# A change to a kernel

A Trainium2 kernel in Tile for eight cores. Each change is traced through the code before it is run; then its result is given, and at the end why.

## The inputs

From the reference program:

~~~python
D_MODEL = 1024
BATCH = 1
SEQ = 256
DEPTH = 1
SB_HEADS = 8
SB_HEAD_DIM = 64
SB_WIDTH = SB_HEADS * SB_HEAD_DIM
DIFF_HEADS = 4
DIFF_HEAD_DIM = 64
DIFF_V_DIM = 2 * DIFF_HEAD_DIM
DIFF_QK_WIDTH = DIFF_HEADS * 2 * DIFF_HEAD_DIM
DIFF_V_WIDTH = DIFF_HEADS * DIFF_V_DIM
N_BRANCHES = 2
IN_WIDTH = 3 * SB_WIDTH + 2 * DIFF_QK_WIDTH + DIFF_V_WIDTH + N_BRANCHES * D_MODEL
Q_BLOCK = 128
N_EXPERTS = 32
TOP_K = 4
D_EXPERT = D_MODEL
SWIGLU_LIMIT = 7.0
SWIGLU_ALPHA = 1.702
RMS_EPS = 1e-6
N_MOD = 6
kernel_name = 'hybrid_sb_diffattn_moe_block'
_drawn_inputs = setup_float32
def setup_float32(seed: int = 0) -> dict:
    key = jax.random.key(0)
    ks = jax.random.split(key, 24)
    D = D_MODEL
    L = DEPTH
    def nrm(k, shape, std):
        return jax.random.normal(k, shape, jnp.float32) * std
    return {
        'x': nrm(ks[0], (BATCH, SEQ, D), 1.0),
        'c': nrm(ks[1], (BATCH, D), 1.0),
        'w_mod': nrm(ks[2], (L, D, N_MOD * D), 0.5 * D ** -0.5),
        'b_mod': nrm(ks[3], (L, N_MOD * D), 0.01),
        'g_pre_mix': 1.0 + nrm(ks[4], (L, D), 0.05),
        'g_post_mix': 1.0 + nrm(ks[5], (L, D), 0.05),
        'w_in': nrm(ks[6], (L, D, IN_WIDTH), D ** -0.5),
        'lambda_q1': nrm(ks[7], (L, DIFF_HEAD_DIM), 0.1),
        'lambda_k1': nrm(ks[8], (L, DIFF_HEAD_DIM), 0.1),
        'lambda_q2': nrm(ks[9], (L, DIFF_HEAD_DIM), 0.1),
        'lambda_k2': nrm(ks[10], (L, DIFF_HEAD_DIM), 0.1),
        'g_subln': 1.0 + nrm(ks[11], (L, DIFF_V_DIM), 0.05),
        'w_branch_sb': nrm(ks[12], (L, SB_WIDTH, D), SB_WIDTH ** -0.5),
        'w_branch_diff': nrm(ks[13], (L, DIFF_V_WIDTH, D), DIFF_V_WIDTH ** -0.5),
        'w_out': nrm(ks[14], (L, D, D), D ** -0.5),
        'g_pre_ffn': 1.0 + nrm(ks[15], (L, D), 0.05),
        'g_post_ffn': 1.0 + nrm(ks[16], (L, D), 0.05),
        'w_router': nrm(ks[17], (L, D, N_EXPERTS), D ** -0.5),
        'b_router': nrm(ks[18], (L, N_EXPERTS), 0.01),
        'w_gate_up': nrm(ks[19], (L, N_EXPERTS, D, 2 * D_EXPERT), D ** -0.5),
        'b_gate_up': nrm(ks[20], (L, N_EXPERTS, 2 * D_EXPERT), 0.01),
        'w_down': nrm(ks[21], (L, N_EXPERTS, D_EXPERT, D), D_EXPERT ** -0.5),
        'b_down': nrm(ks[22], (L, N_EXPERTS, D), 0.01),
    }
def setup_float32(seed=0):
    import zlib
    import numpy as np
    out = dict(_drawn_inputs(seed))
    spreads = {}
    factors = {'lambda_k1': 200.0,
     'lambda_q2': 8.0,
     'lambda_k2': 8.0,
     'g_post_ffn': 4.062,
     'b_router': 2.814,
     'b_gate_up': 8.0,
     'b_down': 8.0,
     'lambda_q1': 64.0}
    for name, (base, spread) in spreads.items():
        noise = np.random.default_rng([zlib.crc32(name.encode()), seed]).standard_normal(out[name].shape)
        drawn = base * np.exp(spread * noise) if base else spread * noise
        out[name] = __import__('jax').numpy.asarray(drawn.astype(out[name].dtype))
    for name, factor in factors.items():
        out[name] = (out[name] * factor).astype(out[name].dtype)
    return out
def setup_inputs():
    return {k: jnp.asarray(v).astype(jnp.bfloat16) for k, v in setup_float32(0).items()}
~~~

## The kernel

This version passes the check below.

~~~python
import math
from contextlib import ExitStack
import concourse.bass as bass
from concourse import mybir
BF = mybir.dt.bfloat16
F32 = mybir.dt.float32
F16 = mybir.dt.float16
I32 = mybir.dt.int32
ACTF = mybir.ActivationFunctionType
ALU = mybir.AluOpType
AX = mybir.AxisListType
ET = mybir.EngineType
AXES = ("core_a", "core_b", "hbm")
GROUPS = [list(range(8))]
NEG = -1.0e30
EPS = 1e-6
LAM_INIT = 0.8 - 0.6 * math.exp(-0.3 * 0)
OUTSTANDING = 4
C = 96
def input_shard_spec():
    return {
        "w_mod": (None, None, AXES),
        "w_branch_sb": (None, None, AXES),
        "w_branch_diff": (None, None, AXES),
        "w_out": (None, AXES, None),
        "w_gate_up": (None, AXES, None, None),
        "b_gate_up": (None, AXES, None),
        "w_down": (None, AXES, None, None),
        "b_down": (None, AXES, None),
    }
def kernel(tc, ins, outs):
    with ExitStack() as st:
        _body(tc, ins, outs[0], st)
def _body(tc, ins, out, st):
    nc = tc.nc
    v, s, g, pe, sy = nc.vector, nc.scalar, nc.gpsimd, nc.tensor, nc.sync
    pid = nc.partition_id(engines=[ET.SP, ET.DVE, ET.Pool])
    hd = pid // 2
    qb = pid % 2
    wp = st.enter_context(tc.sbuf_pool(name="weights", bufs=3))
    cp = st.enter_context(tc.sbuf_pool(name="const", bufs=1))
    early_cm = tc.sbuf_pool(name="early", bufs=1)
    ep = early_cm.__enter__()
    early1_cm = tc.sbuf_pool(name="early1", bufs=1)
    ep1 = early1_cm.__enter__()
    psa_cm = tc.psum_pool(name="psa", bufs=1)
    pa = psa_cm.__enter__()
    def ps(name, dtype=F32, shape=(128, 512)):
        return pa.tile(list(shape), dtype, name=name, tag="ps", bufs=6)
    modall = ep.tile([128, 8, 6], F32, name="modall")
    yall = cp.tile([128, 8, 256], F16, name="yall")
    mixr = cp.tile([128, 8, 256], F16, name="mixr")
    h2all = cp.tile([128, 4, 2, 256], F16, name="h2all")
    comb = cp.tile([128, 2, 32], F32, name="comb")
    finr = mixr
    outall = yall[:].bitcast(BF)
    x1 = cp.tile([128, 256], F32, name="x1")
    cc = st.enter_context(tc.collective(
        replica_groups=GROUPS, sems=13,
        shared_outs=[t[:] for t in (modall, yall, mixr, h2all, comb)]))
    st.enter_context(tc.manual_schedule())
    def xchg(i, dst, src, **kw):
        inc = cc.remote_dma_broadcast_einops(dst, src, remote_sem=cc.sems[i], **kw)
        cc.wait_inc(cc.sems[i], inc, acquire=[dst])
    A2A = dict(rearrange="R (S a) j c -> S (R a) j c", sizes=dict(a=16))
    GAT = dict(repeat="R (j a) c -> S (R a) j c", sizes=dict(a=16))
    hist = []
    def stream(dst, src, n=1.0):
        d = sy.dma_start(out=dst, in_=src)
        left, i = OUTSTANDING - n, len(hist) - 1
        while i >= 0 and left - hist[i][1] > -1e-6:
            left -= hist[i][1]
            i -= 1
        if i >= 0:
            tc.add_manual_dep(
                d.ins, hist[i][0].ins.name,
                mybir.DependencyInfo(mybir.DependencyClass.Sync, mybir.DependencyReason.DATA),
                reason="weight stream depth")
        hist.append((d, n))
    crow = ep1.tile([8, 128], BF, name="crow")
    s.dma_start(out=crow[:], in_=ins["c"][0].rearrange("(k p) -> k p", p=128))
    s.preload_act_table_set("natural_log_exp_and_others")
    xt = ep1.tile([128, 2, 1024], BF, name="xt")
    wm = ep1.tile([128, 8, 768], BF, name="wm")
    xv = ins["x"][0].rearrange("(b p) d -> p b d", p=128)
    wmv = ins["w_mod"][0].rearrange("(k p) f -> p k f", p=128)
    wi = ins["w_in"][0].rearrange("(k p) f -> p k f", p=128)
    stream(xt[:, 0, :], xv[:, 0, :])
    stream(xt[:, 1, :], xv[:, 1, :])
    for i in range(4):
        stream(wm[:, 2 * i:2 * i + 2, :], wmv[:, 2 * i:2 * i + 2, :])
    wqk = ep.tile([128, 8, 128], BF, name="wqk")
    wqd = ep.tile([128, 8, 128], BF, name="wqd")
    wkd = ep.tile([128, 8, 128], BF, name="wkd")
    wv = ep.tile([128, 8, 192], BF, name="wv")
    wgt = ep.tile([128, 8, 256], BF, name="wgt")
    stream(wqd[:], wi[:, :, bass.ds(hd * 128 + 1536, 128)])
    stream(wkd[:], wi[:, :, bass.ds(hd * 128 + 2048, 128)])
    stream(wqk[:, :, 0:64], wi[:, :, bass.ds(pid * 64, 64)])
    stream(wqk[:, :, 64:128], wi[:, :, bass.ds(pid * 64 + 512, 64)])
    stream(wv[:, :, 0:64], wi[:, :, bass.ds(pid * 64 + 1024, 64)])
    stream(wv[:, :, 64:192], wi[:, :, bass.ds(hd * 128 + 2560, 128)])
    stream(wgt[:, :, 0:128], wi[:, :, bass.ds(pid * 128 + 3072, 128)])
    stream(wgt[:, :, 128:256], wi[:, :, bass.ds(pid * 128 + 4096, 128)])
    xown = ep.tile([128, 256], BF, name="xown")
    wbs = ep.tile([128, 8, 128], BF, name="wbs")
    stream(wbs[0:64], ins["w_branch_sb"][0].rearrange("(h p) f -> p h f", p=64))
    wbd = ep.tile([128, 4, 128], BF, name="wbd")
    stream(wbd[:], ins["w_branch_diff"][0].rearrange("(h p) f -> p h f", p=128))
    wo = ep.tile([128, 1024], BF, name="wo")
    stream(wo[:], ins["w_out"][0])
    gus, dns = [], []
    def load_gate_up(e):
        gu = wp.tile([128, 2, 8, 1024], BF, name="gu")
        src = ins["w_gate_up"][0, e].rearrange("(k p) (t h f) -> p h k t f", p=128, t=2, h=2)
        for h in range(2):
            for k in range(8):
                stream(gu[:, h, k, :].rearrange("p (t f) -> p t f", t=2), src[:, h, k])
        gus.append(gu)
    def load_down(e, pieces=()):
        dn = wp.tile([128, 8, 1024], BF, name="dn")
        sd = ins["w_down"][0, e].rearrange("(k p) f -> p k f", p=128)
        if pieces:
            for c, n, ks in pieces:
                k = 0
                for w in ks:
                    stream(dn[:, k:k + w, c:c + n], sd[:, k:k + w, c:c + n], w * n / 1024)
                    k += w
        else:
            for k in range(8):
                stream(dn[:, k, :], sd[:, k, :])
        dns.append(dn)
    load_gate_up(0)
    load_down(0)
    load_gate_up(1)
    load_gate_up(2)
    kmp = ep.tile([128, 256], F32, name="kmp")
    kidx = cp.tile([128, 3 * C], F16, name="kidx")
    pidx = ep1.tile([128, 2], I32, name="pidx")
    fidx = x1[:, 128:256].bitcast(I32)
    g.iota(kmp[:], [[1, 256]], base=0, channel_multiplier=-1, allow_small_or_imprecise_dtypes=True)
    g.iota(kidx[:], [[1, 3 * C]], base=1, channel_multiplier=0, allow_small_or_imprecise_dtypes=True)
    g.iota(pidx[:], [[0, 2]], base=0, channel_multiplier=1)
    g.iota(fidx, [[1, 128]], base=0, channel_multiplier=0)
    rows = ep1.tile([80, 128], BF, name="rows")
    rs = 0
    for nm, n in (("g_pre_mix", 8), ("g_post_mix", 8), ("g_pre_ffn", 8), ("g_post_ffn", 8), ("b_mod", 48)):
        g.dma_start(out=rows[rs:rs + n, :], in_=ins[nm][0].rearrange("(k p) -> k p", p=128))
        rs += n
    brow = ep.tile([64, 128], BF, name="brow")
    lamv = ep.tile([1, 4, 64], BF, name="lamv")
    gsub = ep.tile([1, 128], BF, name="gsub")
    wr = ep.tile([128, 8, 32], BF, name="wr")
    brt = ep.tile([32, 32], BF, name="brt")
    for i, nm in enumerate(("lambda_q1", "lambda_q2", "lambda_k1", "lambda_k2")):
        g.dma_start(out=lamv[:, i, :], in_=ins[nm][:, :])
    g.dma_start(out=gsub[:], in_=ins["g_subln"][:, :])
    g.dma_start(out=brow[:], in_=ins["b_gate_up"][0].rearrange("e (m p) -> (e m) p", p=128))
    id16 = cp.tile([128, 128], F16, name="id16")
    idbf = ep.tile([128, 128], BF, name="idbf")
    id32 = cp.tile([128, 128], F32, name="id32")
    k128 = kmp[:, 0:128]
    stab = ep1.tile([128, 16], F32, name="stab")
    for i in range(8):
        v.memset(stab[:, i:i + 1], 2.0 ** (-2.0 * (i // 2 + 1)))
        v.memset(stab[:, 8 + i:9 + i], 128.0 * (i % 2))
    nones = ep.tile([128, 128], F16, name="nones")
    v.memset(nones[:], -1.0)
    place = cp.tile([128, 48], F16, name="place")
    v.memset(place[:], 0.0)
    ones16 = cp.tile([128, 128], F16, name="ones16")
    v.memset(ones16[:], 1.0)
    gs8 = ep.tile([128, 128], F32, name="gs8")
    v.memset(gs8[0:1, :], 1.0)
    v.tensor_scalar(idbf[:], k128, 0.0, None, ALU.is_equal)
    v.tensor_scalar(id16[:], k128, 0.0, None, ALU.is_equal)
    v.tensor_scalar(id32[:], k128, 0.0, None, ALU.is_equal)
    sl = ep.tile([128, 2], F32, name="sl")
    v.tensor_copy(sl[:, 0:1], stab[:, bass.ds(pid, 1)])
    v.tensor_copy(sl[:, 1:2], stab[:, bass.ds(pid + 8, 1)])
    hT = ep.tile([128, 8, 256], F16, name="hT")
    ss = ep.tile([128, 2], F32, name="ss")
    rx = ep.tile([128, 2], F32, name="rx")
    epst = cp.tile([128, 1], F32, name="epst")
    v.memset(epst[:], EPS)
    xn = xt[:].bitcast(F16)
    pxt0 = pa.tile([128, 4, 2, 128], F16, name="pxt0", tag="big0", bufs=1)
    pxt1 = pa.tile([128, 4, 2, 128], F16, name="pxt1", tag="big1", bufs=1)
    pxt = [pxt0, pxt1]
    def rstd(dst, mean):
        s.activation(dst, mean, ACTF.Ln, bias=epst[:])
        s.activation(dst, dst, ACTF.Exp, scale=-0.5)
    pcr = ps("pcr", BF, (128, 8))
    pe.transpose(pcr[:], crow[:], idbf[0:8, 0:8])
    ca = ep1.tile([128, 8], F32, name="ca")
    cv = ep1.tile([128, 8], F32, name="cv")
    ca16 = ep1.tile([128, 8, 2], F16, name="ca16")
    v.tensor_copy(cv[:], pcr[:])
    s.activation(ca[:], cv[:], ACTF.Exp, scale=-1.0)
    jk = hT[:].rearrange("p k t -> p (k t)")
    s.activation(jk[:, 0:1024], xt[:, 0, :], ACTF.Square, scale=1.0 / 32, accum_out=ss[:, 0:1])
    v.tensor_scalar(ca[:], ca[:], 1.0, None, ALU.add)
    v.reciprocal(ca[:], ca[:])
    v.tensor_tensor(ca[:], ca[:], cv[:], ALU.mult)
    v.tensor_copy(ca16[:, :, 0], ca[:])
    v.tensor_tensor(ca16[:, :, 1], ca[:], ca16[:, :, 0], ALU.subtract)
    v.scalar_tensor_tensor(jk[:, 1024:2048], xt[:, 1, :], 1.0 / 1024, xt[:, 1, :], ALU.mult, ALU.mult, accum_out=ss[:, 1:2])
    rstd(rx[:, 0:1], ss[:, 0:1])
    v.tensor_scalar(xn[:, 0, :], xt[:, 0, :], rx[:, 0:1], None, ALU.mult)
    rstd(rx[:, 1:2], ss[:, 1:2])
    v.tensor_scalar(xn[:, 1, :], xt[:, 1, :], rx[:, 1:2], None, ALU.mult)
    for b in range(2):
        for k in range(8):
            pe.transpose(pxt[k % 2][:, k // 2, b, :], xn[:, b, 128 * k:128 * k + 128], id16[:])
    ntri = ep.tile([128, 128], F16, name="ntri")
    v.tensor_scalar(ntri[:], k128, 0.0, -1.0, ALU.is_le, ALU.mult)
    smask = ep.tile([128, 128], BF, name="smask")
    v.tensor_scalar(smask[:], k128, 0.0, NEG, ALU.is_le, ALU.mult)
    tri = cp.tile([128, 128], F16, name="tri")
    v.tensor_scalar(tri[:], k128, 0.0, None, ALU.is_ge)
    v.tensor_scalar(kmp[:], kmp[:], sl[:, 1:2], NEG, ALU.is_gt, ALU.mult)
    dbias = ep.tile([128, 256], BF, name="dbias")
    v.scalar_tensor_tensor(dbias[:], kidx[:, 0:256], sl[:, 0:1], kmp[:], ALU.mult, ALU.add)
    v.tensor_scalar(pidx[:, 0:1], pidx[:, 0:1], 31, None, ALU.bitwise_and)
    v.tensor_scalar(pidx[:, 1:2], pidx[:, 1:2], 15, None, ALU.bitwise_and)
    v.tensor_scalar(fidx, fidx, 31, None, ALU.bitwise_and)
    pmod = ps("pmod", F32, (128, 6, 2))
    for k in range(8):
        for m in range(6):
            pe.matmul(pmod[:, m, :], wm[:, k, 128 * m:128 * m + 128], ca16[:, k, :],
                      start=(k == 0 and m == 0), stop=(k == 7), skip_group_check=True)
    modmine = ep1.tile([128, 6], F32, name="modmine")
    v.tensor_reduce(modmine[:], pmod[:], AX.X, ALU.add)
    xchg(0, modall[:], modmine[:], repeat="R p f -> S p R f")
    xov = ins["x"][0].rearrange("(b t) d -> b t d", b=2)
    for q in range(4):
        g.dma_start(out=xown[32 * q:32 * q + 32, :], in_=xov[:, bass.ds(pid * 16, 16), 256 * q:256 * q + 256])
    g.dma_start(out=wr[:], in_=ins["w_router"][0].rearrange("(k p) e -> p k e", p=128))
    g.dma_start(out=brt[:], in_=ins["b_router"][:, :].to_broadcast([32, 32]))
    bdn = cp.tile([C + 4, 1024], BF, name="bdn")
    g.dma_start(out=bdn[C:C + 4, :], in_=ins["b_down"][0])
    prow = ps("prow", BF, (128, 80))
    pe.transpose(prow[:, 0:80], rows[:], idbf[0:80, 0:80])
    warm = ps("warm")
    for i in range(36):
        pe.matmul(warm[:, 0:128], nones[:], nones[:], start=True, stop=True)
    vecs = cp.tile([128, 80], F32, name="vecs")
    v.tensor_copy(vecs[:], prow[:, 0:80])
    pm = ep.tile([128, 2], F32, name="pm")
    bones = cp.tile([128, 128], F32, name="bones")
    g.tensor_copy(pm[:], pidx[:])
    g.tensor_copy(bones[:], fidx)
    iota16 = kidx[:, 0:C]
    modf = cp.tile([128, 48], F32, name="modf")
    v.tensor_tensor(modf[:], modall[:].rearrange("p r f -> p (r f)"), vecs[:, 32:80], ALU.add)
    a1 = ep.tile([128, 8], F32, name="a1")
    v.scalar_tensor_tensor(a1[:], modf[:, 8:16], 1.0, vecs[:, 0:8], ALU.add, ALU.mult)
    for k in range(8):
        o = hT[:, k, :].rearrange("p (b t) -> p b t", b=2)
        if k % 2 == 0:
            v.tensor_scalar(o, pxt[0][:, k // 2], a1[:, k:k + 1], modf[:, k:k + 1], ALU.mult, ALU.add)
        else:
            s.activation(o, pxt[1][:, k // 2], ACTF.Identity, scale=a1[:, k:k + 1], bias=modf[:, k:k + 1])
    early1_cm.__exit__(None, None, None)
    early2_cm = tc.sbuf_pool(name="early2", bufs=1, reuse_waits="tile")
    ep2 = early2_cm.__enter__()
    lp = x1[0:1, 0:128].rearrange("p (i f) -> p i f", i=2)
    v.tensor_tensor(lp, lamv[:, 0:2, :], lamv[:, 2:4, :], ALU.mult)
    ls = ep.tile([1, 2], F32, name="ls")
    v.tensor_reduce(ls[:], lp, AX.X, ALU.add)
    s.activation(ls[:], ls[:], ACTF.Exp)
    v.scalar_tensor_tensor(ls[:, 0:1], ls[:, 1:2], -LAM_INIT, ls[:, 0:1], ALU.add, ALU.subtract)
    pqd = ps("pqd")
    pkd = ps("pkd")
    pqk = ps("pqk")
    for k in range(8):
        pe.matmul(pqd[:, 0:256], wqd[:, k, :], hT[:, k, :], start=(k == 0), stop=(k == 7))
    qdT = ep2.tile([128, 128], F16, name="qdT")
    v.tensor_scalar(qdT[:], pqd[:, bass.ds(qb * 128, 128)], 0.125, None, ALU.mult)
    for k in range(8):
        pe.matmul(pkd[:, 0:256], wkd[:, k, :], hT[:, k, :], start=(k == 0), stop=(k == 7))
    kdT = ep2.tile([128, 256], F16, name="kdT")
    s.copy(kdT[:], pkd[:, 0:256])
    for k in range(8):
        pe.matmul(pqk[:, 0:256], wqk[:, k, :], hT[:, k, :], start=(k == 0), stop=(k == 7))
    qT = ep2.tile([64, 256], F16, name="qT")
    kT = ep2.tile([64, 256], F16, name="kT")
    v.tensor_scalar(qT[:], pqk[0:64, 0:256], 0.125, None, ALU.mult)
    s.copy(kT[:], pqk[64:128, 0:256])
    prow2 = pa.tile([128, 64], BF, name="prow2", tag="big0", bufs=1)
    pe.transpose(prow2[:], brow[:], idbf[0:64, 0:64])
    pls = pa.tile([128, 256], F32, name="pls", tag="big1", bufs=1)
    pe.matmul(pls[:, 0:1], gs8[0:1, :], ls[:, 0:1], start=True, stop=True)
    pe.matmul(pls[:, 128:256], ones16[0:1, :], gsub[:], start=True, stop=True)
    zd0 = ps("zd0")
    zd1 = ps("zd1")
    zd = [zd0, zd1]
    for b in range(2):
        pe.matmul(zd[b][:, 0:256], qdT[64 * b:64 * b + 64, :], kdT[64 * b:64 * b + 64, :], start=True, stop=False)
    for b in range(2):
        pe.matmul(zd[b][:, 0:256], idbf[:], dbias[:], start=False, stop=True)
    z0 = ps("z0")
    z1 = ps("z1")
    pe.matmul(z0[:, 0:256], kT[:, 0:128], qT[:, 0:256], start=True, stop=False, skip_group_check=True)
    pe.matmul(z1[:, 0:128], kT[:, 128:256], qT[:, 128:256], start=True, stop=False, skip_group_check=True)
    pe.matmul(z0[:, 0:128], idbf[:], smask[:], start=False, stop=False, skip_group_check=True)
    pe.matmul(z1[:, 0:128], idbf[:], smask[:], start=False, stop=False, skip_group_check=True)
    mx = ep2.tile([128, 2], F32, name="mx")
    ssum = ep2.tile([128, 2], F32, name="ssum")
    pr = ep2.tile([128, 2, 256], F32, name="pr")
    for b in range(2):
        v.tensor_reduce(mx[:, b:b + 1], zd[b][:, 0:256], AX.X, ALU.max, negate=True)
    g.tensor_copy(wbs[64:128], wbs[0:64])
    bgu = cp.tile([128, 64], F32, name="bgu")
    nlam = ep2.tile([128, 1], F32, name="nlam")
    v.tensor_copy(nlam[:], pls[:, 0:1])
    v.tensor_scalar(gs8[:], pls[:, 128:256], 1.0 - LAM_INIT, None, ALU.mult)
    v.tensor_copy(bgu[:], prow2[:])
    v.tensor_scalar(bones[:], bones[:], pm[:, 0:1], 1.0 / 1024, ALU.is_equal, ALU.mult)
    v.tensor_scalar(place[:, 16:32], kidx[:, 0:16], 1.0, pm[:, 1:2], ALU.subtract, ALU.is_equal)
    for b in range(2):
        s.activation(pr[:, b, :], zd[b][:, 0:256], ACTF.Exp, bias=mx[:, b:b + 1], accum_out=ssum[:, b:b + 1])
    ab = ep2.tile([128, 384], F32, name="ab")
    s.activation(ab[:, 0:256], z0[:, 0:256], ACTF.Abs)
    s.activation(ab[:, 256:384], z1[:, 0:128], ACTF.Abs)
    s.activation(ab[:], ab[:], ACTF.Exp, scale=-1.0)
    s.activation(ab[:], ab[:], ACTF.Ln, bias=1.0)
    vs = ep2.tile([128, 2, 192], F16, name="vs")
    pv0 = ps("pv0")
    pv1 = ps("pv1")
    pv = [pv0, pv1]
    for b in range(2):
        for k in range(8):
            pe.matmul(pv[b][:, 0:192], hT[:, k, 128 * b:128 * b + 128], wv[:, k, :], start=(k == 0), stop=(k == 7))
    v.reciprocal(ssum[:], ssum[:])
    v.tensor_tensor(ssum[:, 1:2], ssum[:, 1:2], nlam[:], ALU.mult)
    v.tensor_scalar(pr[:, 1, :], pr[:, 1, :], ssum[:, 1:2], None, ALU.mult)
    wd = ep2.tile([128, 256], F16, name="wd")
    v.scalar_tensor_tensor(wd[:], pr[:, 0, :], ssum[:, 0:1], pr[:, 1, :], ALU.mult, ALU.add)
    v.tensor_copy(vs[:, 0, :], pv[0][:, 0:192])
    pg0 = ps("pg0")
    pg1 = ps("pg1")
    pg = [pg0, pg1]
    gq = []
    def gates(n):
        for _ in range(n):
            i, k = divmod(len(gq), 8)
            pe.matmul(pg[i][:, 0:256], wgt[:, k, 128 * i:128 * i + 128], hT[:, k, :], start=(k == 0), stop=(k == 7))
            gq.append(0)
    pwt = pa.tile([128, 2, 128], F16, name="pwt", tag="big0", bufs=1)
    for k in range(2):
        pe.transpose(pwt[:, k, :], wd[:, 128 * k:128 * k + 128], id16[:])
    wdT = ep2.tile([128, 2, 128], F16, name="wdT")
    v.tensor_copy(wdT[:], pwt[:])
    s.copy(vs[:, 1, :], pv[1][:, 0:192])
    sp = ep2.tile([128, 384], F16, name="sp")
    v.scalar_tensor_tensor(sp[:, 0:256], z0[:, 0:256], 0.0, ab[:, 0:256], ALU.max, ALU.add)
    v.scalar_tensor_tensor(sp[:, 256:384], z1[:, 0:128], 0.0, ab[:, 256:384], ALU.max, ALU.add)
    gates(1)
    pod = pa.tile([128, 128], F32, name="pod", tag="big1", bufs=1)
    for k in range(2):
        pe.matmul(pod[:], wdT[:, k, :], vs[:, k, 64:192], start=(k == 0), stop=(k == 1))
    gates(1)
    pe.matmul(z0[:, 0:256], ntri[:], sp[:, 0:256], start=False, stop=False, skip_group_check=True)
    pe.matmul(z0[:, 128:256], nones[:], sp[:, 256:384], start=False, stop=True, skip_group_check=True)
    pe.matmul(z1[:, 0:128], ntri[:], sp[:, 256:384], start=False, stop=True, skip_group_check=True)
    os_ = ep2.tile([128, 1], F32, name="os_")
    yd = ep2.tile([128, 128], F16, name="yd")
    s.activation(yd[:], pod[:], ACTF.Square, scale=128.0 ** -0.5, accum_out=os_[:])
    ro = ep2.tile([128, 1], F32, name="ro")
    rstd(ro[:], os_[:])
    aT = sp
    s.activation(aT[:, 0:256], z0[:, 0:256], ACTF.Exp)
    s.activation(aT[:, 256:384], z1[:, 0:128], ACTF.Exp)
    v.scalar_tensor_tensor(yd[:], pod[:], ro[:], gs8[:], ALU.mult, ALU.mult)
    gates(2)
    pyd = pa.tile([128, 128], F16, name="pyd", tag="big0", bufs=1)
    pe.transpose(pyd[:], yd[:], id16[:])
    pys = ps("pys")
    pe.matmul(pys[0:64, 0:128], vs[:, 0, 0:64], aT[:, 0:128], start=True, stop=True)
    pe.matmul(pys[64:128, 0:128], vs[:, 0, 0:64], aT[:, 128:256], start=True, stop=False)
    pe.matmul(pys[64:128, 0:128], vs[:, 1, 0:64], aT[:, 256:384], start=False, stop=True)
    yt = ep2.tile([128, 256], F16, name="yt")
    v.tensor_copy(yt[:, 0:128], pyd[:])
    s.copy(yt[:, 128:256], pys[:, 0:128])
    xchg(1, yall[:], yt[:], repeat="R p f -> S p R f")
    gates(4)
    gates(8)
    gt = ep2.tile([128, 2, 256], F32, name="gt")
    for i in range(2):
        s.activation(gt[:, i, :], pg[i][:, 0:256], ACTF.Abs)
        s.activation(gt[:, i, :], gt[:, i, :], ACTF.Exp, scale=-1.0)
        s.activation(gt[:, i, :], gt[:, i, :], ACTF.Ln, bias=1.0)
    gv = ep2.tile([128, 3, 8], F32, name="gv")
    v.tensor_tensor(gv[:, 0, :], modf[:, 16:24], vecs[:, 8:16], ALU.mult)
    v.scalar_tensor_tensor(gv[:, 1, :], modf[:, 32:40], 1.0, vecs[:, 16:24], ALU.add, ALU.mult)
    v.tensor_tensor(gv[:, 2, :], modf[:, 40:48], vecs[:, 24:32], ALU.mult)
    def spread(pool, name, src):
        srcv = src.rearrange("p (q h) -> p h q", h=2)
        t = pool.tile([128, 256], F32, name=name)
        ex = t[:].rearrange("p (h q r) -> p h q r", h=2, q=4)
        v.tensor_copy(ex, srcv.unsqueeze(3).to_broadcast([128, 2, 4, 32]))
        def rest():
            p = ps("p" + name)
            for h in range(2):
                pe.matmul(p[:, 128 * h:128 * h + 128], t[:, 128 * h:128 * h + 128], id32[:], start=True, stop=True)
            s.copy(t[:], p[:, 0:256])
        return t, rest
    gmT, gm_rest = spread(ep2, "gmT", gv[:, 0, :])
    for i in range(2):
        v.scalar_tensor_tensor(gt[:, i, :], pg[i][:, 0:256], 0.0, gt[:, i, :], ALU.min, ALU.subtract)
        s.activation(gt[:, i, :], gt[:, i, :], ACTF.Exp)
    gm_rest()
    a2T, a2_rest = spread(ep2, "a2T", gv[:, 1, :])
    sfT, sf_rest = spread(ep2, "sfT", modf[:, 24:32])
    gfT, gf_rest = spread(cp, "gfT", gv[:, 2, :])
    wr32 = kmp[:].rearrange("p (k e) -> p k e", k=8)
    g.tensor_copy(wr32, wr[:])
    sfb = ep2.tile([128, 8, 32], F32, name="sfb")
    g.tensor_copy(sfb[:], modf[:, 24:32].unsqueeze(2).to_broadcast([128, 8, 32]))
    pbs0 = ps("pbs0")
    pbs1 = ps("pbs1")
    pbs = [pbs0, pbs1]
    for h in range(8):
        for b in range(2):
            pe.matmul(pbs[b][:, 0:128], wbs[64 * b:64 * b + 64, h, :], yall[64 * b:64 * b + 64, h, 128:256],
                      start=(h == 0), stop=(h == 7))
    pbd = ps("pbd")
    for h in range(4):
        pe.matmul(pbd[:, 0:256].rearrange("p (b t) -> p b t", b=2), wbd[:, h, :], yall[:, 2 * h:2 * h + 2, 0:128],
                  start=(h == 0), stop=(h == 3))
    for b in range(2):
        v.tensor_tensor(gt[:, 0, 128 * b:128 * b + 128], pbs[b][:, 0:128], gt[:, 0, 128 * b:128 * b + 128], ALU.mult)
    v.tensor_tensor(gt[:, 1, :], pbd[:, 0:256], gt[:, 1, :], ALU.mult)
    mg = ep2.tile([128, 256], F16, name="mg")
    v.tensor_tensor(mg[:], gt[:, 0, :], gt[:, 1, :], ALU.add)
    mixp = hT[:].rearrange("p k t -> p (k t)").rearrange("p (q b c) -> p q b c", q=4, b=2)
    for h in range(2):
        for b in range(2):
            pm_ = ps("pmx%d%d" % (b, h))
            pe.matmul(pm_[:], mg[:, 128 * b:128 * b + 128], wo[:, 512 * h:512 * h + 512], start=True, stop=True)
            eng = v.tensor_copy if b == 0 else s.copy
            eng(mixp[:, 2 * h:2 * h + 2, b, :], pm_[:].rearrange("p (q c) -> p q c", q=2))
        xchg((2, 8)[h], mixr[:, 4 * h:4 * h + 4], mixp[:, 2 * h:2 * h + 2].rearrange("p q b c -> p (q b) c"), **A2A)
    a2_rest()
    sf_rest()
    plc = ps("plc", F32, (32, 32))
    for k in range(8):
        pe.matmul(plc[:], sfb[:, k, :], wr32[:, k, :], start=(k == 0), stop=(k == 7))
    cst = ep2.tile([32, 32], F32, name="cst")
    v.tensor_tensor(cst[:], plc[:], brt[:], ALU.add)
    def fold(recv, p, lo=0, hi=8):
        for q in range(lo // 2, hi // 2):
            for b in range(2):
                pe.matmul(p[32 * q:32 * q + 32], place[:, 16 - 16 * b:48 - 16 * b], recv[:, 2 * q + b, :],
                          start=(b == 0), stop=(b == 1), skip_group_check=True)
    def row_rstd(name, src, pool, ptile, q2):
        a = pool.tile([128, 1], F32, name="a" + name)
        s.activation(q2, src, ACTF.Square, accum_out=a[:])
        pe.matmul(ptile[:, 0:1], bones[:], a[:], start=True, stop=True)
        r = pool.tile([128, 1], F32, name="r" + name)
        rstd(r[:], ptile[:, 0:1])
        return r
    pmix = ps("pmix")
    fold(mixr, pmix[:, 0:256])
    t1 = pr[:, 0, :]
    rm = row_rstd("m", pmix[:, 0:256], ep2, ps("prm", F32, (128, 2)), gt[:, 0, :])
    v.tensor_tensor(t1, pmix[:, 0:256], gmT[:], ALU.mult)
    v.scalar_tensor_tensor(x1[:], t1, rm[:], xown[:], ALU.mult, ALU.add)
    r1 = row_rstd("f", x1[:], ep2, ps("prf", F32, (128, 2)), gt[:, 1, :])
    v.tensor_tensor(t1, x1[:], a2T[:], ALU.mult)
    ph2 = ps("ph2", F32, (128, 2, 128))
    for h in range(2):
        pe.transpose(ph2[:, h, :], t1[:, 128 * h:128 * h + 128], id32[:])
    h2T = pr[:, 1, :].rearrange("p (h t) -> p h t", h=2)
    v.tensor_copy(h2T, ph2[:])
    h216 = ep2.tile([128, 256], F16, name="h216")
    v.scalar_tensor_tensor(h216[:], t1, r1[:], sfT[:], ALU.mult, ALU.add)
    xchg(3, h2all[:].rearrange("p q b c -> p (q b) c"), h216[:], **GAT)
    plg = ps("plg")
    for q in range(4):
        for h in range(2):
            pe.matmul(plg[0:32, 0:32], h2T[:, h, 32 * q:32 * q + 32], wr32[:, 2 * q + h, :],
                      start=(q + h == 0), stop=(q + h == 4))
    lg = ep2.tile([32, 32], F32, name="lg")
    v.scalar_tensor_tensor(lg[:], plg[0:32, 0:32], r1[0:32, :], cst[:], ALU.mult, ALU.add)
    top = ep2.tile([32, 8], F32, name="top")
    v.max(out=top[:], in_=lg[:])
    ex = ep2.tile([32, 32], F32, name="exl")
    v.tensor_scalar(ex[:], lg[:], top[:, 0:1], None, ALU.subtract)
    s.activation(ex[:], ex[:], ACTF.Exp)
    den = ep2.tile([32, 1], F32, name="den")
    v.scalar_tensor_tensor(ex[:], lg[:], top[:, 3:4], ex[:], ALU.is_ge, ALU.mult, accum_out=den[:])
    cmb = ep2.tile([32, 32], F32, name="cmb")
    v.reciprocal(den[:], den[:])
    v.tensor_scalar(cmb[:], ex[:], den[:], None, ALU.mult)
    xchg(4, comb[:], cmb[:], repeat="R (b a) e -> S (R a) b e", sizes=dict(b=2))
    s.preload_act_table(ACTF.Silu)
    gf_rest()
    psa_cm.__exit__(None, None, None)
    early2_cm.__exit__(None, None, None)
    early_cm.__exit__(None, None, None)
    lp_ = st.enter_context(tc.sbuf_pool(name="late", bufs=1, reuse_waits="tile"))
    pb = st.enter_context(tc.psum_pool(name="psb", bufs=1, reuse_waits="tile"))
    def bank(tag, name, shape=(128, 4, 128), dtype=F32):
        return pb.tile(list(shape), dtype, name=name, tag=tag, bufs=2)
    def msp(name, shape=(128, 512), dtype=F32):
        return pb.tile(list(shape), dtype, name=name, tag="ms", bufs=2)
    o16 = lp_.tile([C + 4, 4, 1024], F16, name="o16")
    g.tensor_copy(o16[C:C + 4, 0, :], bdn[C:C + 4, :])
    warm2 = bank("gg", "warm2", (128, 512))
    for i in range(30):
        pe.matmul(warm2[:, 0:128], ones16[:], ones16[:], start=True, stop=True)
    cw = lp_.tile([128, 2, 4], F32, name="cw")
    v.tensor_copy(cw[:], comb[:, :, bass.ds(pid * 4, 4)])
    sel = lp_.tile([128, 2, 4], F16, name="sel")
    v.tensor_scalar(sel[:], cw[:], 0.0, None, ALU.is_gt)
    ppos = msp("ppos", (128, 3, 4))
    pe.matmul(ppos[:, 0:2, :], tri[:], sel[:], start=True, stop=False, skip_group_check=True)
    pe.matmul(ppos[:, 1, :], ones16[:], sel[:, 0, :], start=False, stop=False, skip_group_check=True)
    for b in range(2):
        pe.matmul(ppos[:, 2, :], ones16[:], sel[:, b, :], start=False, stop=(b == 1), skip_group_check=True)
    cws = lp_.tile([128, 2, 4], F32, name="cws")
    v.tensor_scalar(cws[:], cw[:], 1.0 / 1.702, None, ALU.mult)
    idx = lp_.tile([128, 2, 4], F16, name="idx")
    v.tensor_tensor(idx[:], ppos[:, 0:2, :], sel[:], ALU.mult)
    for i in range(18):
        pe.matmul(warm2[:, 0:128], ones16[:], ones16[:], start=True, stop=True)
    P = lp_.tile([128, 2, 4, C], F16, name="P")
    Pw = lp_.tile([128, 2, 4, C + 4], F16, name="Pw")
    hg = lp_.tile([128, 8, 4, C], F16, name="hg")
    PwT = lp_.tile([C + 4, 4, 256], F16, name="PwT")
    fin = lp_.tile([128, 4, 2, 256], F16, name="fin")
    cnt = lp_.tile([128, 5], I32, name="cnt")
    def gather(P_, hg_, n):
        for k in range(8):
            p = bank(("gg", "uu", "dn", "ms")[k % 4], "phg", (128, 512))
            for b in range(2):
                pe.matmul(p[:, 0:n], h2all[:, k // 2, b, 128 * (k % 2):128 * (k % 2) + 128], P_[:, b],
                          start=(b == 0), stop=(b == 1))
            eng = v.tensor_copy if k % 2 == 0 else s.copy
            eng(hg_[:, k], p[:, 0:n])
    for b in range(2):
        v.tensor_tensor(P[:, b], iota16.unsqueeze(1).to_broadcast([128, 4, C]),
                        idx[:, b, :].unsqueeze(2).to_broadcast([128, 4, C]), ALU.is_equal)
    idf = lp_.tile([128, 2, 4], F32, name="idf")
    v.tensor_copy(idf[:], idx[:])
    v.tensor_copy(cnt[:, 0:4], ppos[:, 2, :])
    v.tensor_reduce(cnt[:, 4:5], cnt[:, 0:4], AX.X, ALU.max)
    gather(P[:].rearrange("p b e s -> p b (e s)"), hg[:].rearrange("p k e s -> p k (e s)"), 4 * C)
    def glu(gu, e, h, hv, act, n, gc, uc):
        pg_ = bank("gg", "pg_")
        pu_ = bank("uu", "pu_")
        for k in range(8):
            for m in range(8):
                pe.matmul((pg_ if m < 4 else pu_)[:, m % 4, 0:n], gu[:, h, k, 128 * m:128 * m + 128], hv(k),
                          start=(k == 0 and m % 4 == 0), stop=(k == 7), skip_group_check=True)
        for m in range(4):
            j = 16 * e + 4 * h + m
            v.tensor_scalar(gc[:, m, 0:n], pg_[:, m, 0:n], bgu[:, j:j + 1], 7.0, ALU.add, ALU.min)
            s.activation(uc[:, m, 0:n], pu_[:, m, 0:n], ACTF.Identity, bias=bgu[:, j + 8:j + 9])
        s.activation(gc[:, :, 0:n], gc[:, :, 0:n], ACTF.Silu, scale=1.702)
        v.tensor_scalar(uc[:, :, 0:n], uc[:, :, 0:n], 7.0, -7.0, ALU.min, ALU.max)
        v.scalar_tensor_tensor(act[:, 4 * h:4 * h + 4, 0:n], uc[:, :, 0:n], 1.0, gc[:, :, 0:n], ALU.add, ALU.mult)
    acts, pds = {}, {}
    def gate_up(e, h):
        if h == 0:
            acts[e] = lp_.tile([128, 8, C], F16, name="act", bufs=4)
        gc = lp_.tile([128, 4, C], F16, name="gc", bufs=2)
        uc = lp_.tile([128, 4, C], F16, name="uc", bufs=2)
        glu(gus[e], e, h, lambda k: hg[:, k, e, :], acts[e], C, gc, uc)
    def down(e, tags, lo=0, hi=8):
        if lo == 0:
            pds[e] = [bank(t, "pd", (C, 512)) for t in tags]
        for k in range(lo, hi):
            for h in range(2):
                pe.matmul(pds[e][h][:], acts[e][:, k, :], dns[e][:, k, 512 * h:512 * h + 512], start=(k == 0), stop=(k == 7))
        if hi == 8:
            for h in range(2):
                (v.tensor_copy, s.copy)[h](o16[0:C, e, 512 * h:512 * h + 512], pds[e][h][:])
    def overflow(py):
        t = [lp_.tile(sh, F16, name=nm) for nm, sh in (
            ("Px", [128, 2, C]), ("hx", [128, 8, C]), ("ax", [128, 8, C]), ("gx", [128, C]),
            ("ux", [128, C]), ("ox", [C, 1024]), ("px", [C, 256]))]
        Px, hx, ax, gx, ux, ox, px = t
        dn = dns[1]
        guf = gus[1][:].rearrange("p h k f -> p (h k f)").rearrange("p (k f) -> p k f", k=8)
        most = nc.values_load(cnt[0:1, 4:5], min_val=0, max_val=256)
        with tc.If(most > C):
            with tc.For_i(0, 4) as e:
                sy.dma_start(out=guf, in_=ins["w_gate_up"][0, bass.ds(e, 1)].rearrange("o (k p) f -> p (o k) f", p=128))
                sy.dma_start(out=dn[:], in_=ins["w_down"][0, bass.ds(e, 1)].rearrange("o (k p) f -> p (o k) f", p=128))
                with tc.For_i(C, 3 * C, C) as base:
                    for b in range(2):
                        v.tensor_scalar(Px[:, b, :], kidx[:, bass.ds(base, C)], idf[:, b, bass.ds(e, 1)], None, ALU.is_equal)
                    for k in range(8):
                        p = bank("gg", "phx", (128, C))
                        for b in range(2):
                            pe.matmul(p[:], h2all[:, k // 2, b, 128 * (k % 2):128 * (k % 2) + 128], Px[:, b, :],
                                      start=(b == 0), stop=(b == 1))
                        v.tensor_copy(hx[:, k], p[:])
                    with tc.For_i(0, 8) as m:
                        pgx = bank("gg", "pgx", (128, C))
                        pux = bank("uu", "pux", (128, C))
                        for k in range(8):
                            for t2, p in ((0, pgx), (1, pux)):
                                pe.matmul(p[:], guf[:, k, bass.ds(m * 128 + 1024 * t2, 128)], hx[:, k], start=(k == 0), stop=(k == 7))
                        v.tensor_scalar(gx[:], pgx[:], bgu[:, bass.ds(e * 16 + m, 1)], 7.0, ALU.add, ALU.min)
                        v.tensor_scalar(ux[:], pux[:], bgu[:, bass.ds(e * 16 + m + 8, 1)], 7.0, ALU.add, ALU.min)
                        v.tensor_scalar(ux[:], ux[:], -7.0, 1.0, ALU.max, ALU.add)
                        s.activation(gx[:], gx[:], ACTF.Silu, scale=1.702)
                        v.tensor_tensor(ax[:, bass.ds(m, 1), :].rearrange("p o c -> p (o c)"), ux[:], gx[:], ALU.mult)
                    for h in range(2):
                        pd = bank("gg", "pdx", (C, 512))
                        for k in range(8):
                            pe.matmul(pd[:], ax[:, k, :], dn[:, k, 512 * h:512 * h + 512], start=(k == 0), stop=(k == 7))
                        v.tensor_copy(ox[:, 512 * h:512 * h + 512], pd[:])
                    p = bank("uu", "ppx", (C, 2, 128), F16)
                    for b in range(2):
                        v.tensor_scalar(Px[:, b, :], Px[:, b, :], cws[:, b, bass.ds(e, 1)], None, ALU.mult)
                        pe.transpose(p[:, b, :], Px[:, b, :], id16[:])
                    v.tensor_copy(px[:].rearrange("p (b t) -> p b t", b=2), p[:])
                    for t, b, c, n in py:
                        pe.matmul(t, px[:, 128 * b:128 * b + 128], ox[:, c:c + n], start=False, stop=False, skip_group_check=True)
    gate_up(0, 0)
    gate_up(0, 1)
    gate_up(1, 0)
    down(0, ("dn", "dn"))
    load_gate_up(3)
    even = (2, 2, 2, 2)
    load_down(1)
    load_down(2, ((0, 512, even), (512, 512, even)))
    load_down(3, ((0, 512, even), (512, 256, even), (768, 256, (2, 2, 2, 1, 1))))
    for b in range(2):
        for e in range(4):
            v.tensor_scalar(Pw[:, b, e, 0:C], iota16, idf[:, b, e:e + 1], cws[:, b, e:e + 1], ALU.is_equal, ALU.mult)
        v.tensor_copy(Pw[:, b, 0:2, C:C + 4], cw[:, b, :].unsqueeze(1).to_broadcast([128, 2, 4]))
    gate_up(1, 1)
    for j in range(2):
        n = C if j else C + 4
        p = msp("ppt", (C + 4, 2, 2, 128), F16)
        for ee in range(2):
            for b in range(2):
                pe.transpose(p[0:n, ee, b, :], Pw[:, b, 2 * j + ee, 0:n], id16[:])
        v.tensor_copy(PwT[0:n, 2 * j:2 * j + 2, :].rearrange("p e (b t) -> p e b t", b=2), p[0:n])
    gate_up(2, 0)
    acc = [[bank(("dn", "ms")[i], "py%d%d" % (b, i), (128, 2, 256)) for i in range(2)] for b in range(2)]
    spot = [(0, 0), (1, 0), (1, 1), (0, 1)]
    py = [(acc[b][spot[q][0]][:, spot[q][1], :], b, 256 * q, 256) for q in range(4) for b in range(2)]
    def scatter(e, part=py):
        n = C if e else C + 4
        for t, b, c, w in part:
            pe.matmul(t, PwT[0:n, e, 128 * b:128 * b + 128], o16[0:n, e, c:c + w],
                      start=(e == 0 and c < 512), stop=(e == 3), skip_group_check=True)
    scatter(0)
    gate_up(2, 1)
    gate_up(3, 0)
    gate_up(3, 1)
    down(1, ("gg", "uu"), 0, 3)
    spare = hg[:].rearrange("p k e s -> p (k e s)")
    actS = spare[:, 0:1024].rearrange("p (k t) -> p k t", k=4)
    actT = spare[0:C, 1024:1536].rearrange("p (k f) -> p k f", k=4)
    pat = bank("gg", "pat", (C, 4, 128), F16)
    for k in range(4):
        pe.transpose(pat[:, k, :], acts[3][:, 4 + k, :], id16[:])
    v.tensor_copy(actT, pat[:])
    down(1, ("gg", "uu"), 3, 5)
    for j in range(2):
        p = bank(("uu", "gg")[j], "pas", (128, 2, 256))
        for i in range(2):
            pe.matmul(p[:, i, :], actT[:, 2 * j + i, :], PwT[0:C, 3, :], start=(i == 0), stop=True, skip_group_check=True)
        (v.tensor_copy, s.copy)[j](actS[:, 2 * j:2 * j + 2, :], p[:])
    down(1, ("gg", "uu"), 5, 8)
    def columns(e, c0, n, lo, hi, split, last=8):
        w = n // split
        engs = ((v.tensor_copy, "gg"), (s.copy, "uu"))
        engs = engs if split == 2 else engs[c0 // 512:c0 // 512 + 1]
        if lo == 0:
            pds[e, c0] = [bank(t, "pdc", (C, w)) for _, t in engs]
        p = pds[e, c0]
        for k in range(lo, hi):
            for j in range(split):
                c = c0 + w * j
                pe.matmul(p[j][:], acts[e][:, k, :], dns[e][:, k, c:c + w], start=(k == 0), stop=(k == last - 1))
        if hi == last:
            for j in range(split):
                c = c0 + w * j
                engs[j][0](o16[0:C, e, c:c + w], p[j][:])
    columns(2, 0, 512, 0, 8, 1)
    scatter(1)
    overflow(py)
    s.preload_act_table_set("natural_log_exp_and_others")
    columns(2, 512, 512, 0, 4, 1)
    scatter(2, py[0:4])
    columns(2, 512, 512, 4, 8, 1)
    def send(q0, nq, sem):
        xchg(sem, finr[:, 2 * q0:2 * (q0 + nq)], fin[:, q0:q0 + nq].rearrange("p q b c -> p (q b) c"), **A2A)
    def direct(lo, hi):
        for k in range(lo, hi):
            for t, b, c, w in py[6:8]:
                pe.matmul(t, actS[:, k - 4, 128 * b:128 * b + 128], dns[3][:, k, c:c + w],
                          start=False, stop=(k == 7), skip_group_check=True)
    def collect(q):
        for t, b, c, w in py[2 * q:2 * q + 2]:
            (v.tensor_copy, s.copy)[b](fin[:, q, b, :], t)
    columns(3, 0, 512, 0, 4, 2)
    scatter(2, py[4:8])
    columns(3, 0, 512, 4, 8, 2)
    columns(3, 512, 256, 0, 4, 2)
    scatter(3, py[0:4])
    collect(1)
    collect(0)
    send(0, 2, 5)
    columns(3, 512, 256, 4, 8, 2)
    columns(3, 768, 256, 0, 4, 2, last=4)
    scatter(3, py[4:6])
    collect(2)
    send(2, 1, 6)
    direct(4, 6)
    scatter(3, py[6:8])
    direct(6, 8)
    collect(3)
    send(3, 1, 10)
    warm3 = bank("gg", "warm3", (128, 512))
    for i in range(6):
        pe.matmul(warm3[:], id16[:], fin[:, 0:2].rearrange("p q b c -> p (q b c)")[:, 0:512], start=True, stop=True)
    pf = bank("uu", "pf", (128, 512))
    fold(finr, pf[:, 0:256])
    y = lp_.tile([128, 256], F32, name="y")
    rf = row_rstd("o", pf[:, 0:256], lp_, bank("gg", "prf2", (128, 2)), y[:])
    yg = lp_.tile([128, 256], F32, name="yg")
    v.tensor_tensor(yg[:], pf[:, 0:256], gfT[:], ALU.mult)
    yb = lp_.tile([128, 256], BF, name="yb")
    v.scalar_tensor_tensor(yb[:], yg[:], rf[:], x1[:], ALU.mult, ALU.add)
    ov = out[0].rearrange("(b p) (q c) -> p q b c", p=128, q=4)
    for q in range(4):
        xchg((7, 9, 11, 12)[q], outall[:, 2 * q:2 * q + 2], yb[32 * q:32 * q + 32], **GAT)
    for q in range(4):
        (sy, s)[q % 2].dma_start(out=ov[:, q], in_=outall[:, 2 * q:2 * q + 2])
~~~

## The check

Each version is built for the chip and then run in the instruction-level simulator with its race detector on. The run must end, and the outputs must be finite and agree with the reference within bounds. A version can fail by a data race, a semaphore race, a deadlock, NaN or inf, wrong values, a read of memory that it has not written, or a refusal by the build. The simulator fills memory that was never written with NaN and refuses most reads of bytes that still belong to an earlier tile. Tile gives a tile its slot at its first write; tiles of one tag take their slots in the order in which the code first writes them, while other ready work may be reordered; a deadlock over slots is found when the kernel is built.

## Change 1, to the kernel above

~~~diff
--- before.py
+++ after.py
@@ -686,8 +686,9 @@
             for j in range(split):
                 c = c0 + w * j
                 engs[j][0](o16[0:C, e, c:c + w], p[j][:])
-    columns(2, 0, 512, 0, 8, 1)
+    columns(2, 0, 512, 0, 4, 1)
     scatter(1)
+    columns(2, 0, 512, 4, 8, 1)
     overflow(py)
     s.preload_act_table_set("natural_log_exp_and_others")
     columns(2, 512, 512, 0, 4, 1)
~~~

### Trace

1. The diff has one hunk. It removes `columns(2, 0, 512, 0, 8, 1)` and puts `columns(2, 0, 512, 0, 4, 1)` before `scatter(1)` and `columns(2, 0, 512, 4, 8, 1)` after it. Touched: one tile of PSUM tag "gg", `pds[2, 0]`, `acts[2]`, `dns[2]`, `o16[0:C, 2, 0:512]`, and, through `scatter(1)`, the `py` regions in tags "dn" and "ms". No semaphore, shape or new buffer.

2. The first call: lo=0, hi=4, split=1, last=8. `w = 512`. `engs[c0 // 512:c0 // 512 + 1]` with c0=0 is `engs[0:1]`, so only `(v.tensor_copy, "gg")`. Since lo is 0, `pds[2, 0]` becomes one [96, 512] F32 tile, 2048 bytes per partition, one bank. The loop gives k=0 (start true), 1, 2, 3 (stop false). `hi == last` is 4 == 8, so no copy happens.

3. The second call: lo=4, hi=8. Does it find the same tile? `p = pds[e, c0]` uses key (2, 0), set in the first call, and no other call writes that key; the later halves use (2, 512). k=4..6 accumulate, k=7 has stop true. `hi == last` holds, so `v.tensor_copy` writes `o16[0:C, 2, 0:512]` once. All eight terms are present, and start occurs only at k=0.

4. Can `scatter(1)` disturb the half-finished sum? For e=1 it takes n=96 and loops over eight entries of `py`, with `start=(e == 0 and c < 512)` false throughout. Its targets are `acc` tiles of tags "dn" and "ms", each [128, 2, 256] F32, also 2048 bytes. The Trainium skill's PSUM page says a `first_mm` clears bits over the bank holding the output on the written quadrants, and only that bank. Start for `pds[2, 0]` fell in a "gg" bank, scatter has no start at all, so neither group clears the other's bits. Two live tiles occupy different banks.

5. The `columns` matmuls lack `skip_group_check`, and the group now stays open across the scatter. The scatter matmuls lie in other banks and carry `skip_group_check=True`. No second start falls on the "gg" tile between k=3 and k=4.

6. Slots of "gg", bufs=2: first writes run in the order `down(1)` pd, `pat`, the second `pas`, then the `pdc` tile. The pd tile frees at the copy in `down(1, ..., 5, 8)`, `pat` at the copy to `actT`, `pas` at `s.copy` into `actS`. All precede the `pdc` tile in code and none needs scatter. During the longer life of `pdc`, does anything inside need "gg"? `scatter(1)` allocates nothing. The next "gg" request is `phx` in `overflow`, after the release copy. No cycle forms.

7. Does `scatter(1)` have its data? It reads `PwT[0:96, 1, ...]`, written by the j=0 copy long before, and `o16[0:96, 1, c:c+256]`, written by the DVE and ScalarE copies at the end of `down(1, ..., 5, 8)`. Four 512-column pairs fewer separate them now, which may make TensorE stall on the copies, but the wait is derived from the tile accesses. Those two copies depend only on matmuls already issued, so a stall ends.

8. Readers of `o16[:, 2]`: `scatter(2, py[0:4])` touches c=0 to 511 and comes after the second call and after `overflow`. The DVE copy writes e=2 columns while scatter reads e=1: disjoint bytes.

9. The conditional block: `overflow(py)` adds to `py` with start false and, when taken, overwrites `dns[1]` and `gus[1]`. Did moving work across it occur? No: both calls and the scatter stay before it, so the pending sum is closed and copied before the block. The half-call reads `dns[2]`, another of three "dn" weight slots, and `acts[2]`, one of four "act" slots; neither is a target in the block. The `py` order remains expert 0, expert 1, overflow, expert 2.

10. Weights: k=4..7 of `dns[2][:, k, 0:512]` come from the first piece of `load_down(2, ...)`, already queued. Their stream reads no result of scatter.

11. Weighing: the riskiest new access is the k=4 matmul that resumes the "gg" sum after eight scatter matmuls. It is closed by `p = pds[e, c0]` together with `start=(k == 0)` and by the separate "dn"/"ms" banks. Arithmetic order within every sum is unchanged, so values should match; the forecast is a pass.

Verdict before the run: it passes the check (chance of passing: 96 in 100).

### Result

The version passed the check.

## Why change 1 passed

A near version deadlocked:

~~~text
concourse.bass_interp.DeadlockException: Deadlock detected!
Tile phx_1714 (needed by I-1685, BassTileConditionalBlock from kernel.py::589) is waiting for a slot of tag 'gg' of pool 'psb' (bufs=2); only 1 of that tag's slots is held (by pdc_1651), but this control-flow block can't start until as many are free as its body uses.
If the tiles on a line above must be live at the same time, raise bufs= for their tag or give some of them another tag.
Core 0, ins I-1815, InstMatmult from kernel.py::684 deadlocked waiting for instruction I-1685, BassTileConditionalBlock from kernel.py::589 to start in instruction I-1815
[cut]
~~~

From that version to this one:

~~~diff
--- before.py
+++ after.py
@@ -689,6 +689,6 @@
     columns(2, 0, 512, 0, 4, 1)
     scatter(1)
+    columns(2, 0, 512, 4, 8, 1)
     overflow(py)
-    columns(2, 0, 512, 4, 8, 1)
     s.preload_act_table_set("natural_log_exp_and_others")
     columns(2, 512, 512, 0, 4, 1)
~~~

The riskiest spot is the "gg" tile `pds[2, 0]`, now held half summed across `scatter(1)`. Two things keep it sound.

First, the sum itself: the second call finds the tile by `p = pds[e, c0]`, and `start=(k == 0)` fires only once. `scatter(1)` has no start, since `e == 0` is false, and writes tiles of tags "dn" and "ms". By the Trainium skill's PSUM page a `first_mm` clears only its own bank.

Second, the slot: `columns(2, 0, 512, 4, 8, 1)` stands before `overflow(py)`, so `hi == last` runs and the copy to `o16` lets the slot go before the conditional block begins. The near version puts that call after `overflow(py)`. Its message says `phx_1714` waits for a "gg" slot while `pdc_1651` holds one of the two, and the block cannot start until as many are free as its body uses. The body writes `phx`, `pgx` and `pdx` there. The matmul I-1815 waits for the block, while the slot would be freed only by the copy after the remaining matmuls. The deciding rule, that a conditional block needs its slots free at its start, comes from the message.

On a chip. No chip run of this version is shown, and a pass in the simulator leaves that open.

The trace in hindsight. The forecast was right. Step 6 decided it: it found that the next "gg" request is `phx` and that it comes after the release copy. It did not state that the block needs its body's slots free before it starts, but the order it gave satisfies that.

Step 7 is false in "Four 512-column pairs fewer": with split=1 each k issues one matmul, so four single 512-column matmuls fewer separate the copies from `scatter(1)`, four left of eight. The conclusion there does not depend on it.

The pass settles, for the simulator, the doubt about the open group in step 5; the one about the slots in step 6 is settled by the build.

To carry over. When an accumulation is split into two calls and the first of them comes before a conditional block, check that the call which copies its PSUM tile out comes before the block too, if the block's body uses so many tiles of the same tag that the slot held is needed. Check too that matmuls issued between the halves start no group in that tile's bank.
